# A change to a kernel

A Trainium2 kernel in Tile. Each change is traced through the code before it is run; then its result is given, and at the end why.

## The inputs

From the reference program:

~~~python
D_MODEL = 1024
BATCH = 1
SEQ = 256
DEPTH = 1
HEAD_DIM = 64
N_ATTN_HEADS = (D_MODEL // 2) // HEAD_DIM
ATTN_WIDTH = N_ATTN_HEADS * HEAD_DIM
MOBA_BLOCK = 256
MOBA_TOPK = 3
Q_CHUNK = 128
SGU_WIDTH = D_MODEL // 2
N_SGU_GROUPS = 8
SGU_GROUP_DIM = SGU_WIDTH // N_SGU_GROUPS
SGU_CHUNK = 128
D_FF = 4 * D_MODEL
N_MOD = 6
IN_WIDTH = 3 * ATTN_WIDTH + 2 * SGU_WIDTH + 2 * D_MODEL
EPS = 1e-6
kernel_name = "hybrid_moba_gmlp_adaln_block"
_first_inputs = setup_inputs
_narrow_inputs = setup_inputs
_drawn_inputs = setup_inputs
def setup_inputs(seed: int = 0) -> dict:
    key = jax.random.key(seed)
    ks = jax.random.split(key, 16)
    f32 = jnp.float32
    nrm = lambda k, shape, s: jax.random.normal(k, shape, f32) * s
    return {
        "x": nrm(ks[0], (BATCH, SEQ, D_MODEL), 1.0),
        "c": nrm(ks[1], (BATCH, D_MODEL), 1.0),
        "w_ada": nrm(ks[2], (DEPTH, D_MODEL, N_MOD * D_MODEL), 0.5 * D_MODEL ** -0.5),
        "b_ada": nrm(ks[3], (DEPTH, N_MOD * D_MODEL), 0.01),
        "g_mix": 1.0 + nrm(ks[4], (DEPTH, D_MODEL), 0.01),
        "w_in": nrm(ks[5], (DEPTH, D_MODEL, IN_WIDTH), D_MODEL ** -0.5),
        "w_proj_attn": nrm(ks[6], (DEPTH, ATTN_WIDTH, D_MODEL), ATTN_WIDTH ** -0.5),
        "g_sgu": 1.0 + nrm(ks[7], (DEPTH, SGU_WIDTH), 0.01),
        "w_sgu": nrm(ks[8], (DEPTH, N_SGU_GROUPS, SGU_CHUNK, SGU_CHUNK), SGU_CHUNK ** -0.5),
        "b_sgu": 1.0 + nrm(ks[9], (DEPTH, N_SGU_GROUPS, SGU_CHUNK), 0.01),
        "w_proj_sgu": nrm(ks[10], (DEPTH, SGU_WIDTH, D_MODEL), SGU_WIDTH ** -0.5),
        "w_out": nrm(ks[11], (DEPTH, D_MODEL, D_MODEL), D_MODEL ** -0.5),
        "g_ffn": 1.0 + nrm(ks[12], (DEPTH, D_MODEL), 0.01),
        "w_ff1": nrm(ks[13], (DEPTH, D_MODEL, D_FF), D_MODEL ** -0.5),
        "w_ff2": nrm(ks[14], (DEPTH, D_FF, D_MODEL), D_FF ** -0.5),
        "g_final": 1.0 + nrm(ks[15], (D_MODEL,), 0.01),
    }
def setup_inputs(seed=0):
    import zlib
    import numpy as np
    out = dict(_first_inputs(seed))
    spreads = {}
    factors = {'b_ada': 3.749, 'g_mix': 8.0, 'g_sgu': 8.0, 'b_sgu': 8.0, 'g_ffn': 8.0, 'g_final': 5.676}
    for name, (base, spread) in spreads.items():
        noise = np.random.default_rng([zlib.crc32(name.encode()), seed]).standard_normal(out[name].shape)
        drawn = base * np.exp(spread * noise) if base else spread * noise
        out[name] = jnp.asarray(drawn.astype(out[name].dtype))
    for name, factor in factors.items():
        out[name] = (out[name] * factor).astype(out[name].dtype)
    return out
def setup_inputs(seed=0):
    out = dict(_narrow_inputs(seed))
    wider = {'g_sgu': 10.09, 'b_sgu': 7.06, 'g_ffn': 6.21, 'g_final': 6.26}
    for name, times in wider.items():
        mean = out[name].mean()
        out[name] = (mean + times * (out[name] - mean)).astype(out[name].dtype)
    return out
def setup_inputs(seed=0):
    import zlib
    import numpy as np
    out = dict(_drawn_inputs(seed))
    spreads = {}
    factors = {}
    for name, (base, spread) in spreads.items():
        noise = np.random.default_rng([zlib.crc32(name.encode()), seed]).standard_normal(out[name].shape)
        drawn = base * np.exp(spread * noise) if base else spread * noise
        out[name] = jnp.asarray(drawn.astype(out[name].dtype))
    for name, factor in factors.items():
        out[name] = (out[name] * factor).astype(out[name].dtype)
    return out
~~~

## The kernel

This version passes the check below.

~~~python
from contextlib import ExitStack
import numpy as np
import concourse.bass as bass
import concourse.tile as tile
from concourse import mybir
from concourse.masks import make_identity
from concourse._compat import with_exitstack
F32 = mybir.dt.float32
F32R = mybir.dt.float32r
BF16 = mybir.dt.bfloat16
AF = mybir.ActivationFunctionType
ALU = mybir.AluOpType
AX = mybir.AxisListType
P = 128
S = 256
D = 1024
KT = D // P
NH = 8
DH = 64
NP = NH // 2
DFF = 4096
NU = DFF // 256
EPS = 1e-6
NEG = -3.0e38
SHIFT1, SCALE1, GATE1, SHIFT2, SCALE2, GATE2 = (8 * i for i in range(6))
G_MIX, G_FFN, G_FIN, G_SGU = 48, 56, 64, 72
C_COL = 76
NCOL = 84
class InOrder:
    def __init__(self, tc, engine):
        self.tc, self.engine, self.pinned = tc, engine, True
    def __getattr__(self, name):
        op = getattr(self.engine, name)
        pin = self.tc.keep_in_program_order if self.pinned else (lambda i: i)
        return lambda *a, **k: pin(op(*a, **k))
@with_exitstack
def block_kernel(ctx, tc, xT, cols, wsguT, bsgu, w_a1, w_1, w_a, w_m, w_f, out):
    nc = tc.nc
    PE, DVE, ACT = (InOrder(tc, e) for e in (nc.tensor, nc.vector, nc.scalar))
    const = ctx.enter_context(tc.tile_pool(name="const", bufs=1))
    act = ctx.enter_context(tc.tile_pool(name="act", bufs=1))
    wk = ctx.enter_context(tc.tile_pool(name="wk", bufs=2))
    raws = ctx.enter_context(tc.tile_pool(name="raws", bufs=5))
    his = ctx.enter_context(tc.tile_pool(name="his", bufs=4))
    los = ctx.enter_context(tc.tile_pool(name="los", bufs=3))
    ps = ctx.enter_context(tc.tile_pool(name="ps", bufs=8, space=bass.MemoryType.PSUM))
    def bank():
        return ps.tile([P, 512], F32, name="bank", tag="bank")
    def load(src, pieces=1):
        t = raws.tile([P, 2048], F32, name="raw", tag="raw")
        n = 2048 // pieces
        for i in range(pieces):
            nc.sync.dma_start(out=t[:, n * i:n * i + n], in_=src[:, n * i:n * i + n])
        return t
    def mm3(out, wh, wl, ah, al, first, last, **kw):
        PE.matmul(out=out, lhsT=wh, rhs=ah, start=first, stop=False, **kw)
        PE.matmul(out=out, lhsT=wh, rhs=al, start=False, stop=False, **kw)
        PE.matmul(out=out, lhsT=wl, rhs=ah, start=False, stop=last, **kw)
    cols_sb = const.tile([P, NCOL], F32, name="cols_sb")
    nc.sync.dma_start(out=cols_sb, in_=cols)
    x_sb = act.tile([P, KT, S], F32, name="x_sb")
    for i in range(2):
        nc.sync.dma_start(out=x_sb[:, 4 * i:4 * i + 4], in_=xT[:, 4 * i:4 * i + 4])
    ada = {0: load(w_a1[0], 2)}
    wraw = {0: load(w_1[0], 4)}
    ada[1] = load(w_a1[1])
    wraw[1] = load(w_1[1], 2)
    idle = wk.tile([P, 12 * P], BF16, name="idle", tag="pt")[:, 0:512]
    DVE.memset(idle, 0.0)
    idle_ps = bank()
    def spin(n):
        for _ in range(n):
            PE.matmul(out=idle_ps, lhsT=idle[:, 0:P], rhs=idle, start=True, stop=True)
    ones = const.tile([P, P], F32, name="ones")
    DVE.memset(ones, 1.0)
    nhalf = const.tile([P, 2], F32, name="nhalf")
    DVE.memset(nhalf, -0.5)
    ident = const.tile([P, P], F32, name="ident")
    make_identity(nc, ident)
    maskf = const.tile([P, 2, P], F32, name="maskf", tag="m1")
    DVE.memset(maskf, 0.0)
    nc.gpsimd.affine_select(
        out=maskf, in_=maskf, pattern=[[0, 2], [-1, P]], compare_op=ALU.is_ge,
        fill=NEG, base=0, channel_multiplier=1)
    eps = const.tile([P, 1], F32, name="eps")
    DVE.memset(eps, EPS)
    def sums(o, sq, first, last):
        for t in range(2):
            PE.matmul(out=o[:, t:t + 1], lhsT=sq[:, P * t:P * t + P], rhs=ones[:, 0:1], start=first and t == 0,
                      stop=last, skip_group_check=t == 1)
    def rstd(o, n):
        ms = wk.tile([P, 2], F32, name="ms", tag="ms")
        ACT.activation(out=ms, in_=o[:, 0:2], func=AF.Identity, scale=1.0 / n, bias=eps)
        rs = wk.tile([P, 2], F32, name="rs", tag="rs")
        nc.gpsimd.tensor_tensor(out=rs, in0=ms, in1=nhalf, op=ALU.pow)
        return rs
    def spread(rs):
        rp = bank()
        for t in range(2):
            PE.matmul(out=rp[:, P * t:P * t + P], lhsT=rs[:, t:t + 1].broadcast_to([P, P]), rhs=ident,
                      start=t == 0, stop=True, skip_group_check=t == 1)
        return rp
    c_col = cols_sb[:, C_COL:C_COL + KT]
    cs = const.tile([P, KT], F32, name="cs")
    ACT.activation(out=cs, in_=c_col, func=AF.Tanh, scale=0.5)
    DVE.scalar_tensor_tensor(out=cs, in0=cs, scalar=1.0, in1=c_col, op0=ALU.add, op1=ALU.mult)
    csb = const.tile([P, D], F32, name="csb")
    cps = [bank(), bank()]
    for kt in range(KT):
        w = slice(P * (kt % 4), P * (kt % 4) + P)
        PE.matmul(out=cps[kt // 4][:, w], lhsT=cs[:, kt:kt + 1].broadcast_to([P, P]), rhs=ident,
                  start=kt % 4 == 0, stop=True, skip_group_check=kt % 4 > 0)
    ss = bank()
    sqs = [act.tile([P, 2, S], F32, name="sq", tag=t) for t in ("q1", "q2", "o1", "o2")]
    for i in range(4):
        ACT.activation(out=sqs[i], in_=x_sb[:, 2 * i:2 * i + 2], func=AF.Square)
        if i:
            DVE.tensor_tensor(out=sqs[0], in0=sqs[0], in1=sqs[i], op=ALU.add)
    DVE.tensor_tensor(out=sqs[0][:, 0], in0=sqs[0][:, 0], in1=sqs[0][:, 1], op=ALU.add)
    sums(ss, sqs[0][:, 0], True, True)
    for i in range(2):
        ACT.copy(out=csb[:, 512 * i:512 * i + 512], in_=cps[i])
    spin(4)
    rs1 = rstd(ss, D)
    identb = const.tile([P, P], BF16, name="identb")
    mask = const.tile([P, 2, P], BF16, name="mask")
    acol = const.tile([P, 2, KT], F32, name="acol")
    bcol = const.tile([P, 2, KT], F32, name="bcol")
    gcol = const.tile([P, 2, KT], F32, name="gcol")
    pre = const.tile([P, 2, KT], F32, name="pre")
    for n, (sc, g) in enumerate(((SCALE1, G_MIX), (SCALE2, G_FFN))):
        DVE.scalar_tensor_tensor(
            out=pre[:, n], in0=cols_sb[:, sc:sc + KT], scalar=1.0, in1=cols_sb[:, g:g + KT],
            op0=ALU.add, op1=ALU.mult)
    def dot(raw, i):
        junk = wk.tile([P, D], BF16, name="junk", tag="t512b")
        acc = wk.tile([P, 1], F32, name="acc", tag="acc", bufs=4)
        DVE.scalar_tensor_tensor(
            out=junk, in0=raw[:, D * i:D * i + D], scalar=0.5, in1=csb, op0=ALU.mult, op1=ALU.mult, accum_out=acc)
        return acc
    def column(acc, part, kt):
        n = part // GATE2 if part in (GATE1, GATE2) else part // SHIFT2
        at = slice(kt, kt + 1)
        b = cols_sb[:, part + kt:part + kt + 1]
        if part in (SCALE1, SCALE2):
            g = (G_MIX, G_FFN)[n]
            DVE.scalar_tensor_tensor(out=acol[:, n, at], in0=acc, scalar=cols_sb[:, g + kt:g + kt + 1],
                                     in1=pre[:, n, at], op0=ALU.mult, op1=ALU.add)
        elif part in (SHIFT1, SHIFT2):
            DVE.tensor_tensor(out=bcol[:, n, at], in0=acc, in1=b, op=ALU.add)
        else:
            DVE.tensor_scalar(out=gcol[:, n, at], in0=acc, scalar1=b, scalar2=(0.5, 1.0)[n],
                              op0=ALU.add, op1=ALU.mult)
    NM = 18
    AT = (0, 2, 3, 4, 5, 6, 7, 8, 9, 10, 15, 16)
    stream = []
    for n in range(NM):
        stream.append(("w", n, w_m[n]))
        if n in AT:
            stream.append(("a", AT.index(n), w_a[(0, 4, 1, 5, 2, 6, 3, 7, 8, 9, 10, 11)[AT.index(n)]]))
    order = [0, 2, 4]
    for u in range(NU - 1):
        order.append(2 * u + 1)
        if u + 3 < NU:
            order.append(2 * (u + 3))
    order.append(2 * NU - 1)
    for i, k in enumerate(order):
        stream.append(("w", NM + i, w_f[k]))
        if i in (4, 8, 12, 16):
            stream.append(("a", 12 + i // 4 - 1, w_a[12 + i // 4 - 1]))
    raw_of = {}
    parts = {}
    def pieces(n):
        return (4, 2)[n] if n < 2 else 1
    def fetch(kind, n):
        while (kind, n) not in raw_of:
            k, m, src = stream.pop(0)
            raw_of[k, m] = load(src, pieces(m) if k == "w" else 1)
        return raw_of.pop((kind, n))
    his_of = {}
    def high(n):
        if n < NM + 2 * NU:
            raw = fetch("w", n)
            hi = his.tile([P, 2048], F32R, name="whi", tag="whi")
            m = 2048 // pieces(n)
            for i in range(pieces(n)):
                ACT.copy(out=hi[:, m * i:m * i + m], in_=raw[:, m * i:m * i + m])
            his_of[n] = raw, hi
    def low(n):
        if n < NM + 2 * NU:
            raw, hi = his_of.pop(n)
            lo = los.tile([P, 2048], F32R, name="wlo", tag="wlo")
            m = 2048 // pieces(n)
            for i in range(pieces(n)):
                w = slice(m * i, m * i + m)
                DVE.tensor_tensor(out=lo[:, w], in0=raw[:, w], in1=hi[:, w].bitcast(F32), op=ALU.subtract)
            parts[n] = hi, lo
    def prepare(n):
        low(n)
        high(n + 2)
    def ada_dots(m, half):
        i = (0, 4, 1, 5, 2, 6, 3, 7, 8, 9, 10, 11, 12, 13, 14, 15)[m]
        if half == 0:
            raw_of["d", m] = fetch("a", m)
        raw = raw_of["d", m]
        column(dot(raw, half), (SCALE2, GATE1, SHIFT2, GATE2)[i // 4], 2 * (i % 4) + half)
    hh = act.tile([P, KT, S], F32R, name="hh", tag="b1")
    hl = act.tile([P, KT, S], F32R, name="hl", tag="b2")
    rb1 = wk.tile([P, S], F32, name="rb1", tag="sqa", bufs=1)
    xn = act.tile([P, KT, S + 2], F32, name="xn", tag="b3")
    wsg = const.tile([P, 8, P], F32, name="wsg", tag="c4")
    bsg = const.tile([P, NP, P], F32, name="bsg")
    for kt in range(KT):
        if kt + 2 < KT:
            ada[kt + 2] = load(w_a1[kt + 2], 2 if kt + 2 == KT - 1 else 1)
            wraw[kt + 2] = load(w_1[kt + 2], 4 if kt + 2 == KT - 1 else 2)
        raw, w_raw = ada.pop(kt), wraw.pop(kt)
        np_ = 4 if kt in (0, KT - 1) else 2
        wh = his.tile([P, 2048], F32R, name="whi", tag="whi")
        wl = los.tile([P, 2048], F32R, name="wlo", tag="wlo")
        hf = wk.tile([P, S], F32, name="hf", tag="hf", bufs=2)
        wp = [slice(2048 // np_ * i, 2048 // np_ * (i + 1)) for i in range(np_)]
        def w_hi(i):
            ACT.copy(out=wh[:, wp[i]], in_=w_raw[:, wp[i]])
        def w_lo(i):
            DVE.tensor_tensor(out=wl[:, wp[i]], in0=w_raw[:, wp[i]], in1=wh[:, wp[i]].bitcast(F32), op=ALU.subtract)
        def cols_ab():
            column(da, SCALE1, kt)
            column(db, SHIFT1, kt)
        def h_hi():
            a, b = acol[:, 0, kt:kt + 1], bcol[:, 0, kt:kt + 1]
            ACT.activation(out=hh[:, kt], in_=xn[:, kt, 0:S], func=AF.Identity, scale=a, bias=b)
            DVE.tensor_scalar(out=hf, in0=xn[:, kt, 0:S], scalar1=a, scalar2=b, op0=ALU.mult, op1=ALU.add)
        def h_lo():
            DVE.tensor_tensor(out=hl[:, kt], in0=hf, in1=hh[:, kt].bitcast(F32), op=ALU.subtract)
        da, db = dot(raw, 0), dot(raw, 1)
        if kt == 0:
            for i in range(3):
                w_hi(i)
            cols_ab()
            rp = spread(rs1)
            spin(4)
            DVE.tensor_tensor(out=xn[:, 0, 0:S], in0=x_sb[:, 0], in1=rp[:, 0:S], op=ALU.mult)
            h_hi()
            w_lo(0)
            ACT.copy(out=rb1, in_=rp[:, 0:S])
            for i in range(1, KT):
                nc.gpsimd.tensor_tensor(out=xn[:, i, 0:S], in0=x_sb[:, i], in1=rb1, op=ALU.mult)
            w_lo(1)
            h_lo()
            w_lo(2)
            w_hi(3)
            w_lo(3)
            qk_ps = [bank() for _ in range(4)]
            vv_ps = [[bank() for _ in range(2)] for _ in range(2)]
        else:
            w_hi(0)
            cols_ab()
            h_hi()
            w_lo(0)
            w_hi(1)
            h_lo()
            for i in range(1, np_):
                w_lo(i)
                if i + 1 < np_:
                    w_hi(i + 1)
        f, l = kt == 0, kt == KT - 1
        for ft in range(8):
            o = qk_ps[ft // 2][:, S * (ft % 2):S * (ft % 2) + S]
            w = slice(P * ft, P * ft + P)
            mm3(o, wh[:, w], wl[:, w], hh[:, kt], hl[:, kt], f and ft % 2 == 0, l,
                skip_group_check=ft % 2 == 1)
        for n in range(2):
            w = slice(1024 + 512 * n, 1536 + 512 * n)
            for t in range(2):
                tk = slice(P * t, P * t + P)
                o = vv_ps[n][t]
                PE.matmul(out=o, lhsT=hh[:, kt, tk], rhs=wh[:, w], start=f, stop=False)
                PE.matmul(out=o, lhsT=hl[:, kt, tk], rhs=wh[:, w], start=False, stop=False)
                PE.matmul(out=o, lhsT=hh[:, kt, tk], rhs=wl[:, w], start=False, stop=l)
    PE.pinned = DVE.pinned = ACT.pinned = False
    high(0)
    low(0)
    DVE.tensor_copy(out=identb, in_=ident)
    DVE.tensor_copy(out=mask, in_=maskf)
    qT = act.tile([P, NP, S], F32, name="qT", tag="q1")
    kT = act.tile([P, NP, S], F32, name="kT", tag="q2")
    for j in range(2):
        ACT.activation(out=qT[:, 2 * j:2 * j + 2], in_=qk_ps[j], func=AF.Copy, scale=DH ** -0.5)
    for j in range(2):
        ACT.copy(out=kT[:, 2 * j:2 * j + 2], in_=qk_ps[2 + j])
    high(1)
    low(1)
    high(2)
    high(3)
    v_sb = act.tile([P, 2, 512], F32, name="v_sb")
    vs_sb = act.tile([P, 2, 512], F32, name="vs_sb")
    vss = const.tile([P, 2], F32, name="vss")
    for t in range(2):
        ACT.copy(out=v_sb[:, t], in_=vv_ps[0][t])
    for t in range(2):
        ACT.activation(out=vs_sb[:, t], in_=vv_ps[1][t], func=AF.Gelu_apprx_tanh)
    for t in range(2):
        vj = wk.tile([P, 512], F32, name="vj", tag="t512a")
        ACT.activation(out=vj, in_=vs_sb[:, t], func=AF.Square, accum_out=vss[:, t:t + 1])
    u_sb = act.tile([P, NP, S], F32, name="u_sb", tag="u1")
    ga_sb = act.tile([P, KT, S + 2], F32, name="ga_sb", tag="b3")
    gb_sb = act.tile([P, KT, S + 2], F32, name="gb_sb", tag="b4")
    oh = act.tile([P, NP, S], F32R, name="oh", tag="o1")
    ol = act.tile([P, NP, S], F32R, name="ol", tag="o2")
    yh = act.tile([P, NP, S], F32R, name="yh", tag="q1")
    yl = act.tile([P, NP, S], F32R, name="yl", tag="q2")
    def wide(n, ah, al, nk, base=0):
        wh, wl = parts[n]
        o = bank()
        for ko in range(nk):
            for i in range(2):
                w = slice(base + 256 * ko + P * i, base + 256 * ko + P * i + P)
                mm3(o[:, S * i:S * i + S], wh[:, w], wl[:, w], ah[:, ko], al[:, ko],
                    ko == 0 and i == 0, ko == nk - 1, skip_group_check=i == 1)
        return o
    def attn_scores(j):
        banks = [bank(), bank()]
        for i in range(2):
            r = slice(DH * i, DH * i + DH)
            b = banks[i]
            PE.matmul(out=b[:, 0:S], lhsT=qT[r, j, P:S], rhs=kT[r, j, :], start=True, stop=False,
                      skip_group_check=True)
        for i in range(2):
            r = slice(DH * i, DH * i + DH)
            b = banks[i]
            PE.matmul(out=b[:, S:S + P], lhsT=qT[r, j, 0:P], rhs=kT[r, j, 0:P], start=False, stop=False,
                      skip_group_check=True)
        for b in banks:
            PE.matmul(out=b[:, P:S + P], lhsT=identb, rhs=mask, start=False, stop=True, skip_group_check=True)
        return banks
    def attn_exp(banks):
        pr = wk.tile([P, 2, 3 * P], F32, name="pr", tag="pr", bufs=3)
        sm = wk.tile([P, 2, 2], F32, name="sm", tag="sm", bufs=2)
        for i in range(2):
            b = banks[i]
            mx = wk.tile([P, 2], F32, name="mx", tag="mx", bufs=4)
            DVE.tensor_reduce(out=mx[:, 0:1], in_=b[:, 0:S], axis=AX.X, op=ALU.max, negate=True)
            DVE.tensor_reduce(out=mx[:, 1:2], in_=b[:, S:S + P], axis=AX.X, op=ALU.max, negate=True)
            ACT.activation(out=pr[:, i, 0:S], in_=b[:, 0:S], func=AF.Exp, bias=mx[:, 0:1],
                           accum_out=sm[:, i, 0:1])
            ACT.activation(out=pr[:, i, S:S + P], in_=b[:, S:S + P], func=AF.Exp, bias=mx[:, 1:2],
                           accum_out=sm[:, i, 1:2])
        return pr, sm
    def attn_norm(pr, sm):
        rc = wk.tile([P, 2, 2], F32, name="rc", tag="rc", bufs=2)
        DVE.reciprocal(out=rc, in_=sm)
        for i in range(2):
            ACT.activation(out=pr[:, i, 0:S], in_=pr[:, i, 0:S], func=AF.Copy, scale=rc[:, i, 0:1])
            ACT.activation(out=pr[:, i, S:S + P], in_=pr[:, i, S:S + P], func=AF.Copy, scale=rc[:, i, 1:2])
    def attn_turn(pr):
        pt = wk.tile([P, 2, 3 * P], F32, name="pt", tag="pt")
        for i in range(2):
            b = bank()
            PE.transpose(out=b[:, 0:P], in_=pr[:, i, S:S + P], identity=ident)
            PE.transpose(out=b[:, P:S], in_=pr[:, i, 0:P], identity=ident)
            PE.transpose(out=b[:, S:S + P], in_=pr[:, i, P:S], identity=ident)
            ACT.copy(out=pt[:, i], in_=b[:, 0:3 * P])
        return pt
    def attn_out(j, pt):
        o = bank()
        for k in range(2):
            for i in range(2):
                r = slice(DH * i, DH * i + DH)
                w = slice(DH * (2 * j + i), DH * (2 * j + i) + DH)
                if k == 0:
                    PE.matmul(out=o[r, 0:S], lhsT=v_sb[:, 0, w], rhs=pt[:, i, 0:S], start=True, stop=False)
                else:
                    PE.matmul(out=o[r, P:S], lhsT=v_sb[:, 1, w], rhs=pt[:, i, S:S + P], start=False, stop=True)
        ACT.copy(out=oh[:, j], in_=o[:, 0:S])
        return o
    def attn_low(j, o):
        DVE.tensor_tensor(out=ol[:, j], in0=o[:, 0:S], in1=oh[:, j].bitcast(F32), op=ALU.subtract)
    def sgu_z(j):
        o = bank()
        for t in range(2):
            for i in range(2):
                g = 2 * j + i
                PE.matmul(out=o[DH * i:DH * i + DH, P * t:P * t + P], lhsT=vs_sb[:, t, DH * g:DH * g + DH],
                          rhs=wsg[:, g], start=t == 0, stop=True, skip_group_check=t == 1)
        return o
    def sgu_gate(j, o):
        y = wk.tile([P, S], F32, name="y", tag="hf")
        DVE.scalar_tensor_tensor(
            out=y.rearrange("p (c t) -> p c t", c=2), in0=o[:, 0:S].rearrange("p (c t) -> p c t", c=2),
            scalar=cols_sb[:, G_SGU + j:G_SGU + j + 1], in1=bsg[:, j:j + 1].broadcast_to([P, 2, P]),
            op0=ALU.mult, op1=ALU.add)
        DVE.tensor_tensor(out=y, in0=y, in1=u_sb[:, j], op=ALU.mult)
        ACT.copy(out=yh[:, j], in_=y)
        return y
    def sgu_low(j, y):
        DVE.tensor_tensor(out=yl[:, j], in0=y, in1=yh[:, j].bitcast(F32), op=ALU.subtract)
    sc, ex, tp, po, zo = {}, {}, {}, {}, {}
    A0, S0, TD, OD = 1, 5, 2, 3
    for n in range(10):
        j = n - A0
        if 0 <= j < NP:
            sc[j] = attn_scores(j)
        if 0 <= j - TD < NP:
            tp[j - TD] = attn_turn(ex.pop(j - TD)[0])
        if 0 <= j - OD < NP:
            po[j - OD] = attn_out(j - OD, tp.pop(j - OD))
        if n == 0:
            nc.sync.dma_start(out=wsg, in_=wsguT)
            for i in range(2):
                nc.sync.dma_start(
                    out=bsg[64 * i:64 * i + 64],
                    in_=bass.AP(tensor=bsgu.tensor, offset=128 * i, ap=[[0, 64], [256, NP], [1, P]]))
            nc.gpsimd.affine_select(
                out=wsg, in_=wsg, pattern=[[0, 8], [1, P]], compare_op=ALU.is_ge,
                fill=0.0, base=0, channel_multiplier=-1)
        z = n - S0
        if 0 <= z < NP:
            zo[z] = sgu_z(z)
        if n in AT:
            ada_dots(AT.index(n), 0)
        if 0 <= j < NP:
            ex[j] = attn_exp(sc.pop(j))
        prepare(n + 2)
        o = wide(n, hh, hl, KT)
        if n == 0:
            vms = const.tile([P, 2], F32, name="vms")
            DVE.tensor_scalar(out=vms, in0=vss, scalar1=1.0 / 512, scalar2=EPS, op0=ALU.mult, op1=ALU.add)
            vrs = const.tile([P, 2], F32, name="vrs")
            nc.gpsimd.tensor_tensor(out=vrs, in0=vms, in1=nhalf, op=ALU.pow)
            for t in range(2):
                ACT.activation(out=vs_sb[:, t], in_=vs_sb[:, t], func=AF.Copy, scale=vrs[:, t:t + 1])
        if 0 <= j < NP:
            attn_norm(*ex[j])
        if 0 <= z < NP:
            y = sgu_gate(z, zo.pop(z))
        if n in AT:
            ada_dots(AT.index(n), 1)
        if 0 <= j - OD < NP:
            attn_low(j - OD, po.pop(j - OD))
        if 0 <= z < NP:
            sgu_low(z, y)
        m = n - 2
        if n < 2:
            dst, func, scale = u_sb[:, 2 * n:2 * n + 2], AF.Gelu_apprx_tanh, 1.0
        else:
            dst, func, scale = (ga_sb, gb_sb)[m // 4][:, 2 * (m % 4):2 * (m % 4) + 2, 0:S], AF.Tanh, 0.5
        ACT.activation(out=dst, in_=o.rearrange("p (i t) -> p i t", i=2), func=func, scale=scale)
    mh = act.tile([P, KT, S], F32R, name="mh", tag="b1")
    ml = act.tile([P, KT, S], F32R, name="ml", tag="b2")
    for j in range(4):
        n = 10 + j
        prepare(n + 2)
        t = []
        if n in AT:
            ada_dots(AT.index(n), 0)
        for k, (ah, al, g) in enumerate(((oh, ol, ga_sb), (yh, yl, gb_sb))):
            o = wide(n, ah, al, 4, 1024 * k)
            y = wk.tile([P, 2, S], F32, name="yg", tag=f"t512{'ab'[k]}")
            DVE.scalar_tensor_tensor(out=y, in0=g[:, 2 * j:2 * j + 2, 0:S], scalar=1.0,
                                     in1=o.rearrange("p (i t) -> p i t", i=2), op0=ALU.add, op1=ALU.mult)
            t.append(y)
            if k == 0 and n in AT:
                ada_dots(AT.index(n), 1)
        DVE.tensor_tensor(out=t[0], in0=t[0], in1=t[1], op=ALU.add)
        js = slice(2 * j, 2 * j + 2)
        ACT.copy(out=mh[:, js], in_=t[0])
        DVE.tensor_tensor(out=ml[:, js], in0=t[0], in1=mh[:, js].bitcast(F32), op=ALU.subtract)
    ZW = S + 2
    zh = act.tile([P, KT, ZW], F32R, name="zh", tag="b3")
    zl = act.tile([P, KT, ZW], F32R, name="zl", tag="b4")
    zero = const.tile([P, KT], F32, name="zero")
    nc.gpsimd.memset(zero, 0.0)
    sq2 = wk.tile([P, S], F32, name="sq2", tag="sqa", bufs=1)
    for j in range(4):
        n = 14 + j
        prepare(n + 2)
        if n in AT:
            ada_dots(AT.index(n), 0)
            ada_dots(AT.index(n), 1)
        o = wide(n, mh, ml, KT)
        if j == 3:
            ACT.copy(out=zh[:, :, S + 1], in_=zero)
            ACT.copy(out=zl[:, :, S + 1], in_=zero)
            ACT.copy(out=zh[:, :, S], in_=bcol[:, 1])
            DVE.tensor_tensor(out=zl[:, :, S], in0=bcol[:, 1], in1=zh[:, :, S].bitcast(F32), op=ALU.subtract)
        fts = (2 * j, 2 * j + 1)
        for ft in fts:
            i = ft % 2
            DVE.scalar_tensor_tensor(
                out=x_sb[:, ft], in0=o[:, S * i:S * i + S], scalar=gcol[:, 0, ft:ft + 1], in1=x_sb[:, ft],
                op0=ALU.mult, op1=ALU.add)
            ACT.activation(out=zh[:, ft, 0:S], in_=x_sb[:, ft], func=AF.Copy, scale=acol[:, 1, ft:ft + 1])
        sqp = wk.tile([P, 2, S], F32, name="sqp", tag="t512a")
        ACT.activation(out=sqp, in_=x_sb[:, 2 * j:2 * j + 2], func=AF.Square)
        for ft in fts:
            DVE.scalar_tensor_tensor(
                out=zl[:, ft, 0:S], in0=x_sb[:, ft], scalar=acol[:, 1, ft:ft + 1],
                in1=zh[:, ft, 0:S].bitcast(F32), op0=ALU.mult, op1=ALU.subtract)
        if j == 0:
            DVE.tensor_tensor(out=sq2, in0=sqp[:, 0], in1=sqp[:, 1], op=ALU.add)
        else:
            for i in range(2):
                DVE.tensor_tensor(out=sq2, in0=sq2, in1=sqp[:, i], op=ALU.add)
    rb2 = const.tile([P, S], F32, name="rb2", tag="m1")
    slot = NM
    def ff1(n, half=None):
        wh, wl = parts[n]
        o = [bank(), bank()]
        for ko in range(KT):
            for i in range(2):
                w = slice(256 * ko + P * i, 256 * ko + P * i + P)
                mm3(o[i][:, 0:ZW], wh[:, w], wl[:, w], zh[:, ko], zl[:, ko], ko == 0, ko == KT - 1)
            if ko == 3 and half:
                half()
        return o
    def relu2(o):
        r = wk.tile([P, 2, S], F32, name="r", tag="t512a")
        bw = wk.tile([P, 2], F32, name="bw", tag="bw")
        r2 = wk.tile([P, 2, S], F32, name="r2", tag="t512b")
        fh = wk.tile([P, 6 * P], F32R, name="fh", tag="pr", bufs=3)[:, 0:512].rearrange("p (i t) -> p i t", i=2)
        for i in range(2):
            DVE.tensor_copy(out=bw[:, i:i + 1], in_=o[i][:, S:S + 1])
            DVE.tensor_tensor(out=r[:, i], in0=o[i][:, 0:S], in1=rb2, op=ALU.mult)
        for i in range(2):
            ACT.activation(out=r[:, i], in_=r[:, i], func=AF.Relu, bias=bw[:, i:i + 1])
        ACT.activation(out=r2, in_=r, func=AF.Square)
        ACT.copy(out=fh, in_=r2)
        return r2, fh
    def relu2_low(r2, fh):
        fl = wk.tile([P, 6 * P], F32R, name="fl", tag="pt")[:, 0:512].rearrange("p (i t) -> p i t", i=2)
        DVE.tensor_tensor(out=fl, in0=r2, in1=fh.bitcast(F32), op=ALU.subtract)
        return fh, fl
    acc = []
    def ff2(n, fts, wp, a, first, last):
        wh, wl = wp
        fh, fl = a
        if not acc:
            acc.extend(bank() for _ in range(4))
        for ft in fts:
            o = acc[ft // 2][:, S * (ft % 2):S * (ft % 2) + S]
            for i in range(2):
                w = slice(1024 * i + P * ft, 1024 * i + P * ft + P)
                mm3(o, wh[:, w], wl[:, w], fh[:, i], fl[:, i], first and i == 0 and ft % 2 == 0,
                    last and i == 1, skip_group_check=ft % 2 == 1)
    f = {}
    a = {}
    ss2 = bank()
    def spread2():
        rp = spread(rs2)
        ACT.copy(out=rb2, in_=rp[:, 0:S])
    prepare(slot + 2)
    f[0] = ff1(slot)
    sums(ss2, sq2, True, True)
    rs2 = rstd(ss2, D)
    slot += 1
    prepare(slot + 2)
    f[1] = ff1(slot, spread2)
    a[0] = relu2(f.pop(0))
    slot += 1
    prepare(slot + 2)
    a[1] = relu2(f.pop(1))
    a[0] = relu2_low(*a[0])
    f[2] = ff1(slot)
    slot += 1
    for n in range(NU - 2):
        prepare(slot + 2)
        a[n + 1] = relu2_low(*a[n + 1])
        if n in (1, 3, 5, 7):
            ada_dots(12 + n // 2, 0)
        ff2(n, range(KT), parts[slot], a.pop(n), n == 0, False)
        a[n + 2] = relu2(f.pop(n + 2))
        slot += 1
        if n + 3 < NU:
            prepare(slot + 2)
            if n in (1, 3, 5, 7):
                ada_dots(12 + n // 2, 1)
            f[n + 3] = ff1(slot)
            slot += 1
    a[NU - 1] = relu2_low(*a[NU - 1])
    PE.pinned = DVE.pinned = ACT.pinned = True
    sq3 = act.tile([P, 2, S], F32, name="sq3", tag="u1")
    yg = act.tile([P, KT, S], F32, name="yg", tag="b1")
    ss3 = bank()
    sqs = []
    for j in range(4):
        fts = (2 * j, 2 * j + 1)
        for n in (NU - 2, NU - 1):
            ff2(n, fts, parts[slot + n - NU + 2], a[n], False, n == NU - 1)
        sq = sq3 if j == 0 else wk.tile([P, 2, S], F32, name="sqt", tag="t512a")
        for i, ft in enumerate(fts):
            DVE.scalar_tensor_tensor(out=x_sb[:, ft], in0=acc[j][:, S * i:S * i + S], scalar=gcol[:, 1, ft:ft + 1],
                                     in1=x_sb[:, ft], op0=ALU.mult, op1=ALU.add)
            if j == 3:
                ACT.activation(out=sq[:, i], in_=x_sb[:, ft], func=AF.Square)
        if j < 3:
            ACT.activation(out=sq, in_=x_sb[:, 2 * j:2 * j + 2], func=AF.Square)
            if j:
                DVE.tensor_tensor(out=sq3, in0=sq3, in1=sq, op=ALU.add)
            if j == 2:
                nc.gpsimd.tensor_tensor(out=sq3[:, 0], in0=sq3[:, 0], in1=sq3[:, 1], op=ALU.add)
        for ft in fts:
            g = cols_sb[:, G_FIN + ft:G_FIN + ft + 1]
            if j < 3:
                ACT.activation(out=yg[:, ft], in_=x_sb[:, ft], func=AF.Copy, scale=g)
            else:
                DVE.tensor_scalar(out=yg[:, ft], in0=x_sb[:, ft], scalar1=g, scalar2=None, op0=ALU.mult)
    ob = [[bank() for _ in range(2)] for _ in range(2)]
    def turn(ft):
        for t in range(2):
            PE.transpose(out=ob[t][ft // 4][:, P * (ft % 4):P * (ft % 4) + P], in_=yg[:, ft, P * t:P * t + P],
                         identity=ident)
    for ft in range(4):
        turn(ft)
    for q, first, last in ((sq3[:, 0], True, False), (sq[:, 0], False, False), (sq[:, 1], False, True)):
        sums(ss3, q, first, last)
    for ft in range(4, KT):
        turn(ft)
    rs3 = rstd(ss3, D)
    ys = act.tile([P, 2, D], F32, name="ys", tag="b2")
    for h in range(2):
        for t in range(2):
            y = ys[:, t, 512 * h:512 * h + 512]
            if t == 0:
                ACT.activation(out=y, in_=ob[t][h], func=AF.Copy, scale=rs3[:, t:t + 1])
            else:
                DVE.tensor_scalar(out=y, in0=ob[t][h], scalar1=rs3[:, t:t + 1], scalar2=None, op0=ALU.mult)
            nc.sync.dma_start(out=out[t][:, 512 * h:512 * h + 512], in_=y)
def _ko(w, cols):
    k, n = w.shape
    return w.reshape(k // P, P, n // cols, cols).transpose(2, 1, 0, 3).reshape(n // cols, P, (k // P) * cols)
def kernel(**inputs):
    import concourse.bacc as bacc
    from concourse.bass_utils import run_bass_kernel_spmd
    a = {k: np.asarray(v) for k, v in inputs.items()}
    wada = a["w_ada"][0].T.reshape(6, KT, P, D)
    win = a["w_in"][0]
    pair = lambda i, j: np.stack([wada[i], wada[j]], axis=2).reshape(KT, P, 2 * D)
    two = lambda i: wada[i].reshape(4, 2, P, D).transpose(0, 2, 1, 3).reshape(4, P, 2 * D)
    colv = [a["b_ada"][0].reshape(48, P), a["g_mix"][0].reshape(8, P), a["g_ffn"][0].reshape(8, P),
            a["g_final"].reshape(8, P), a["g_sgu"][0].reshape(4, P), a["c"].reshape(8, P)]
    wf1 = _ko(a["w_ff1"][0], 256)
    wf2 = a["w_ff2"][0].reshape(NU, 2, P, D).transpose(0, 2, 1, 3).reshape(NU, P, 2 * D)
    ins = {
        "xT": a["x"][0].T.reshape(KT, P, S).transpose(1, 0, 2),
        "cols": np.concatenate(colv, axis=0).T,
        "wsguT": a["w_sgu"][0].transpose(2, 0, 1),
        "bsgu": a["b_sgu"][0],
        "w_a1": pair(1, 0),
        "w_1": np.concatenate([win[:, 0:1536], win[:, 2048:2560]], axis=1).reshape(KT, P, 2048),
        "w_a": np.concatenate([two(i) for i in (4, 2, 3, 5)], axis=0),
        "w_m": np.concatenate([
            _ko(win[:, 1536:2048], 256), _ko(win[:, 2560:4608], 256),
            np.concatenate([_ko(a["w_proj_attn"][0], 256), _ko(a["w_proj_sgu"][0], 256)], axis=2),
            _ko(a["w_out"][0], 256)], axis=0),
        "w_f": np.stack([wf1, wf2], axis=1).reshape(2 * NU, P, 2048),
    }
    nc = bacc.Bacc("TRN2", target_bir_lowering=False, num_devices=1)
    arrays, args = {}, []
    for name, v in ins.items():
        v = np.ascontiguousarray(v)
        arrays[f"in_{name}"] = v
        args.append(nc.dram_tensor(f"in_{name}", v.shape, mybir.dt.from_np(v.dtype), kind="ExternalInput").ap())
    args.append(nc.dram_tensor("out_0_dram", (2, P, D), F32, kind="ExternalOutput").ap())
    with tile.TileContext(nc) as tc:
        block_kernel(tc, *args)
    r = run_bass_kernel_spmd(nc, [arrays], core_ids=[0])
    return np.asarray(r.results[0]["out_0_dram"]).reshape(1, S, D)
~~~

## The check

Each version is built for the chip and then run in the instruction-level simulator with its race detector on. The run must end, and the outputs must be finite and agree with the reference within bounds. A version can fail by a data race, a semaphore race, a deadlock, NaN or inf, wrong values, a read of memory that it has not written, or a refusal by the build. The simulator fills memory that was never written with NaN and refuses most reads of bytes that still belong to an earlier tile. Tile gives a tile its slot at its first write; tiles of one tag take their slots in the order in which the code first writes them, while other ready work may be reordered; a deadlock over slots is found when the kernel is built. The race detector takes semaphore waits and drains, with what follows from them, as order. Queue order serves between TensorE's matmuls and transposes, except in the row-tile case below; on another engine it does not order a compute instruction's write after an earlier compute instruction's read, whatever the distance. It also counts as data races, when nothing orders them, two engines on one PSUM bank and 32-partition quadrant, reads included; two matmuls from different row tiles of one tiling mode into one bank and quadrant; and two Pool instructions in which different Q7 cores both read or both write the same 16 partitions, the cores being counted from each operand's start partition. A wait on an engine's compute instruction covers its earlier compute instructions. Most reads of SBUF or PSUM bytes last written under another tensor's name are refused, padding included.

## Change 1, to the kernel above

~~~diff
--- before.py
+++ after.py
@@ -34,7 +34,7 @@
         pin = self.tc.keep_in_program_order if self.pinned else (lambda i: i)
         return lambda *a, **k: pin(op(*a, **k))
 @with_exitstack
-def block_kernel(ctx, tc, xT, cols, wsguT, bsgu, w_a1, w_1, w_a, w_m, w_f, out):
+def block_kernel(ctx, tc, x, xT, cols, wsguT, bsgu, w_a1, w_1, w_a, w_m, w_f, out):
     nc = tc.nc
     PE, DVE, ACT = (InOrder(tc, e) for e in (nc.tensor, nc.vector, nc.scalar))
     const = ctx.enter_context(tc.tile_pool(name="const", bufs=1))
@@ -58,13 +58,15 @@
         PE.matmul(out=out, lhsT=wl, rhs=ah, start=False, stop=last, **kw)
     cols_sb = const.tile([P, NCOL], F32, name="cols_sb")
     nc.sync.dma_start(out=cols_sb, in_=cols)
+    xt = act.tile([P, 2, D], F32, name="xt", tag="b4")
+    for t in range(2):
+        nc.sync.dma_start(out=xt[:, t], in_=x[t])
     x_sb = act.tile([P, KT, S], F32, name="x_sb")
-    for i in range(2):
-        nc.sync.dma_start(out=x_sb[:, 4 * i:4 * i + 4], in_=xT[:, 4 * i:4 * i + 4])
     ada = {0: load(w_a1[0], 2)}
     wraw = {0: load(w_1[0], 4)}
     ada[1] = load(w_a1[1])
     wraw[1] = load(w_1[1], 2)
+    ada[2] = load(w_a1[2])
     idle = wk.tile([P, 12 * P], BF16, name="idle", tag="pt")[:, 0:512]
     DVE.memset(idle, 0.0)
     idle_ps = bank()
@@ -100,6 +102,8 @@
             PE.matmul(out=rp[:, P * t:P * t + P], lhsT=rs[:, t:t + 1].broadcast_to([P, P]), rhs=ident,
                       start=t == 0, stop=True, skip_group_check=t == 1)
         return rp
+    rs1 = const.tile([P, 2], F32, name="rs1")
+    nc.gpsimd.tensor_tensor(out=rs1, in0=ones[:, 0:2], in1=nhalf, op=ALU.pow)
     c_col = cols_sb[:, C_COL:C_COL + KT]
     cs = const.tile([P, KT], F32, name="cs")
     ACT.activation(out=cs, in_=c_col, func=AF.Tanh, scale=0.5)
@@ -110,18 +114,24 @@
         w = slice(P * (kt % 4), P * (kt % 4) + P)
         PE.matmul(out=cps[kt // 4][:, w], lhsT=cs[:, kt:kt + 1].broadcast_to([P, P]), rhs=ident,
                   start=kt % 4 == 0, stop=True, skip_group_check=kt % 4 > 0)
-    ss = bank()
-    sqs = [act.tile([P, 2, S], F32, name="sq", tag=t) for t in ("q1", "q2", "o1", "o2")]
-    for i in range(4):
-        ACT.activation(out=sqs[i], in_=x_sb[:, 2 * i:2 * i + 2], func=AF.Square)
-        if i:
-            DVE.tensor_tensor(out=sqs[0], in0=sqs[0], in1=sqs[i], op=ALU.add)
-    DVE.tensor_tensor(out=sqs[0][:, 0], in0=sqs[0][:, 0], in1=sqs[0][:, 1], op=ALU.add)
-    sums(ss, sqs[0][:, 0], True, True)
+    spin(8)
     for i in range(2):
-        ACT.copy(out=csb[:, 512 * i:512 * i + 512], in_=cps[i])
-    spin(4)
-    rs1 = rstd(ss, D)
+        DVE.tensor_copy(out=csb[:, 512 * i:512 * i + 512], in_=cps[i])
+    ms1 = const.tile([P, 2], F32, name="ms1")
+    for t in range(2):
+        sq = act.tile([P, D], F32, name="sq", tag=("q1", "q2")[t])
+        ACT.activation(out=sq, in_=xt[:, t], func=AF.Square, scale=D ** -0.5, accum_out=ms1[:, t:t + 1])
+        nc.gpsimd.tensor_scalar(out=rs1[:, t:t + 1], in0=ms1[:, t:t + 1], scalar1=EPS, scalar2=-0.5,
+                                op0=ALU.add, op1=ALU.pow)
+    DVE.tensor_scalar(out=xt[:, 0], in0=xt[:, 0], scalar1=rs1[:, 0:1], scalar2=None, op0=ALU.mult)
+    for w in (slice(0, P), slice(P, D)):
+        ACT.activation(out=xt[:, 1, w], in_=xt[:, 1, w], func=AF.Copy, scale=rs1[:, 1:2])
+    xps = [bank() for _ in range(4)]
+    for t in range(2):
+        for kt in range(KT):
+            at = S * (kt % 2) + P * t
+            PE.transpose(out=xps[kt // 2][:, at:at + P], in_=xt[:, t, P * kt:P * kt + P], identity=ident)
+    spin(6)
     identb = const.tile([P, P], BF16, name="identb")
     mask = const.tile([P, 2, P], BF16, name="mask")
     acol = const.tile([P, 2, KT], F32, name="acol")
@@ -144,10 +154,17 @@
         b = cols_sb[:, part + kt:part + kt + 1]
         if part in (SCALE1, SCALE2):
             g = (G_MIX, G_FFN)[n]
-            DVE.scalar_tensor_tensor(out=acol[:, n, at], in0=acc, scalar=cols_sb[:, g + kt:g + kt + 1],
-                                     in1=pre[:, n, at], op0=ALU.mult, op1=ALU.add)
+            b = pre[:, n, at]
+            g = cols_sb[:, (G_MIX, G_FFN)[n] + kt:(G_MIX, G_FFN)[n] + kt + 1]
+            if n == 0:
+                ACT.activation(out=acol[:, n, at], in_=acc, func=AF.Identity, scale=g, bias=b)
+            else:
+                DVE.scalar_tensor_tensor(out=acol[:, n, at], in0=acc, scalar=g, in1=b, op0=ALU.mult, op1=ALU.add)
         elif part in (SHIFT1, SHIFT2):
-            DVE.tensor_tensor(out=bcol[:, n, at], in0=acc, in1=b, op=ALU.add)
+            if n == 0:
+                ACT.activation(out=bcol[:, n, at], in_=acc, func=AF.Identity, bias=b)
+            else:
+                DVE.tensor_tensor(out=bcol[:, n, at], in0=acc, in1=b, op=ALU.add)
         else:
             DVE.tensor_scalar(out=gcol[:, n, at], in0=acc, scalar1=b, scalar2=(0.5, 1.0)[n],
                               op0=ALU.add, op1=ALU.mult)
@@ -206,78 +223,73 @@
         column(dot(raw, half), (SCALE2, GATE1, SHIFT2, GATE2)[i // 4], 2 * (i % 4) + half)
     hh = act.tile([P, KT, S], F32R, name="hh", tag="b1")
     hl = act.tile([P, KT, S], F32R, name="hl", tag="b2")
-    rb1 = wk.tile([P, S], F32, name="rb1", tag="sqa", bufs=1)
-    xn = act.tile([P, KT, S + 2], F32, name="xn", tag="b3")
+    xn = act.tile([P, KT, S], F32, name="xn", tag="b3")
     wsg = const.tile([P, 8, P], F32, name="wsg", tag="c4")
     bsg = const.tile([P, NP, P], F32, name="bsg")
+    qk_ps = [bank() for _ in range(4)]
+    vv_ps = [[bank() for _ in range(2)] for _ in range(2)]
     for kt in range(KT):
+        f, l = kt == 0, kt == KT - 1
         if kt + 2 < KT:
-            ada[kt + 2] = load(w_a1[kt + 2], 2 if kt + 2 == KT - 1 else 1)
+            if kt:
+                ada[kt + 2] = load(w_a1[kt + 2], 2 if kt + 2 == KT - 1 else 1)
             wraw[kt + 2] = load(w_1[kt + 2], 4 if kt + 2 == KT - 1 else 2)
         raw, w_raw = ada.pop(kt), wraw.pop(kt)
-        np_ = 4 if kt in (0, KT - 1) else 2
+        np_ = 4 if f or l else 2
         wh = his.tile([P, 2048], F32R, name="whi", tag="whi")
         wl = los.tile([P, 2048], F32R, name="wlo", tag="wlo")
         hf = wk.tile([P, S], F32, name="hf", tag="hf", bufs=2)
         wp = [slice(2048 // np_ * i, 2048 // np_ * (i + 1)) for i in range(np_)]
+        xk = xps[0][:, 0:S] if f else xn[:, kt]
+        a, b = acol[:, 0, kt:kt + 1], bcol[:, 0, kt:kt + 1]
         def w_hi(i):
             ACT.copy(out=wh[:, wp[i]], in_=w_raw[:, wp[i]])
         def w_lo(i):
             DVE.tensor_tensor(out=wl[:, wp[i]], in0=w_raw[:, wp[i]], in1=wh[:, wp[i]].bitcast(F32), op=ALU.subtract)
-        def cols_ab():
+        def keep(i):
+            ACT.copy(out=xn[:, 2 * i:2 * i + 2], in_=xps[i].rearrange("p (i t) -> p i t", i=2))
+        da = dot(raw, 0)
+        if f:
             column(da, SCALE1, kt)
-            column(db, SHIFT1, kt)
-        def h_hi():
-            a, b = acol[:, 0, kt:kt + 1], bcol[:, 0, kt:kt + 1]
-            ACT.activation(out=hh[:, kt], in_=xn[:, kt, 0:S], func=AF.Identity, scale=a, bias=b)
-            DVE.tensor_scalar(out=hf, in0=xn[:, kt, 0:S], scalar1=a, scalar2=b, op0=ALU.mult, op1=ALU.add)
-        def h_lo():
-            DVE.tensor_tensor(out=hl[:, kt], in0=hf, in1=hh[:, kt].bitcast(F32), op=ALU.subtract)
-        da, db = dot(raw, 0), dot(raw, 1)
-        if kt == 0:
-            for i in range(3):
-                w_hi(i)
-            cols_ab()
-            rp = spread(rs1)
-            spin(4)
-            DVE.tensor_tensor(out=xn[:, 0, 0:S], in0=x_sb[:, 0], in1=rp[:, 0:S], op=ALU.mult)
-            h_hi()
+        db = dot(raw, 1)
+        w_hi(0)
+        if not f:
+            column(da, SCALE1, kt)
+        column(db, SHIFT1, kt)
+        ACT.activation(out=hh[:, kt], in_=xk, func=AF.Identity, scale=a, bias=b)
+        if f:
+            DVE.tensor_scalar(out=hf, in0=xk, scalar1=a, scalar2=b, op0=ALU.mult, op1=ALU.add)
+        else:
+            ACT.activation(out=hf, in_=xk, func=AF.Identity, scale=a, bias=b)
             w_lo(0)
-            ACT.copy(out=rb1, in_=rp[:, 0:S])
-            for i in range(1, KT):
-                nc.gpsimd.tensor_tensor(out=xn[:, i, 0:S], in0=x_sb[:, i], in1=rb1, op=ALU.mult)
-            w_lo(1)
-            h_lo()
+        w_hi(1)
+        DVE.tensor_tensor(out=hl[:, kt], in0=hf, in1=hh[:, kt].bitcast(F32), op=ALU.subtract)
+        if f:
+            w_lo(0)
+        w_lo(1)
+        if np_ == 4:
+            w_hi(2)
             w_lo(2)
+            if f:
+                keep(0)
+                keep(1)
             w_hi(3)
             w_lo(3)
-            qk_ps = [bank() for _ in range(4)]
-            vv_ps = [[bank() for _ in range(2)] for _ in range(2)]
-        else:
-            w_hi(0)
-            cols_ab()
-            h_hi()
-            w_lo(0)
-            w_hi(1)
-            h_lo()
-            for i in range(1, np_):
-                w_lo(i)
-                if i + 1 < np_:
-                    w_hi(i + 1)
-        f, l = kt == 0, kt == KT - 1
-        for ft in range(8):
-            o = qk_ps[ft // 2][:, S * (ft % 2):S * (ft % 2) + S]
-            w = slice(P * ft, P * ft + P)
-            mm3(o, wh[:, w], wl[:, w], hh[:, kt], hl[:, kt], f and ft % 2 == 0, l,
-                skip_group_check=ft % 2 == 1)
+            if f:
+                keep(2)
+                keep(3)
+        for fts in (range(0, 4), range(4, 8)) if np_ == 4 else (range(0, 8),):
+            for p, (w, h) in enumerate(((wh, hh), (wh, hl), (wl, hh))):
+                for ft in fts:
+                    PE.matmul(out=qk_ps[ft // 2][:, S * (ft % 2):S * (ft % 2) + S], lhsT=w[:, P * ft:P * ft + P],
+                              rhs=h[:, kt], start=f and p == 0 and ft % 2 == 0, stop=l and p == 2,
+                              skip_group_check=ft % 2 == 1)
         for n in range(2):
-            w = slice(1024 + 512 * n, 1536 + 512 * n)
-            for t in range(2):
-                tk = slice(P * t, P * t + P)
-                o = vv_ps[n][t]
-                PE.matmul(out=o, lhsT=hh[:, kt, tk], rhs=wh[:, w], start=f, stop=False)
-                PE.matmul(out=o, lhsT=hl[:, kt, tk], rhs=wh[:, w], start=False, stop=False)
-                PE.matmul(out=o, lhsT=hh[:, kt, tk], rhs=wl[:, w], start=False, stop=l)
+            c = slice(1024 + 512 * n, 1536 + 512 * n)
+            for p, (h, w) in enumerate(((hh, wh), (hl, wh), (hh, wl))):
+                for t in range(2):
+                    PE.matmul(out=vv_ps[n][t], lhsT=h[:, kt, P * t:P * t + P], rhs=w[:, c],
+                              start=f and p == 0, stop=l and p == 2)
     PE.pinned = DVE.pinned = ACT.pinned = False
     high(0)
     low(0)
@@ -407,6 +419,7 @@
             po[j - OD] = attn_out(j - OD, tp.pop(j - OD))
         if n == 0:
             nc.sync.dma_start(out=wsg, in_=wsguT)
+            nc.sync.dma_start(out=x_sb, in_=xT)
             for i in range(2):
                 nc.sync.dma_start(
                     out=bsg[64 * i:64 * i + 64],
@@ -642,6 +655,7 @@
     wf1 = _ko(a["w_ff1"][0], 256)
     wf2 = a["w_ff2"][0].reshape(NU, 2, P, D).transpose(0, 2, 1, 3).reshape(NU, P, 2 * D)
     ins = {
+        "x": a["x"][0].reshape(2, P, D),
         "xT": a["x"][0].T.reshape(KT, P, S).transpose(1, 0, 2),
         "cols": np.concatenate(colv, axis=0).T,
         "wsguT": a["w_sgu"][0].transpose(2, 0, 1),
~~~

### Trace

1. The hunks, in order.
- New argument `x`, shape (2,128,1024).
- New tile `xt` [P,2,D] f32, tag `b4`, two DMAs; the early `x_sb` DMAs go; `ada[2]` becomes the fifth early `raw` load.
- `rs1` becomes a const tile [P,2], first written by a Pool `pow`.
- The `ss`/`sqs` block goes. `csb` copies move to DVE; `ms1` comes from ACT Square with `accum_out`; a Pool `tensor_scalar` (add, pow) writes `rs1`; `xt` is scaled in place; 16 transposes fill four banks `xps`.
- `column` with n == 0 moves to ACT for SCALE1 and SHIFT1.
- The kt loop: `rb1` goes, `xn` shrinks to [P,KT,S] and is filled by `keep`; `qk_ps`, `vv_ps` are declared before the loop; matmuls are reordered by pass p.
- The `x_sb` DMA moves to n == 0 of the attention loop.
- The host adds `"x"` first in `ins`.

2. Arguments. `ins` starts x, xT, cols, as does the signature. `x[t]` is [128,1024] with tokens on partitions, the shape of `xt[:, t]`.

3. Tags and space. `xt` is 2·1024·4 = 8192 B; `b4` is sized by `gb_sb` at 8·258·4 = 8256 B. `sq` is 4096 B, equal to `qT` and `kT` in `q1`, `q2`. `xt` is last read by the transposes and `gb_sb` is first written at n = 6. `ms1` and `rs1` add two padded tiny tiles. SBUF growth is negligible.

4. Can five `raw` slots deadlock? ada0, w0, ada1, w1, ada2 fill them. At kt=0, w2 needs ada0, freed after the two `dot` calls, which read it and `csb`. At kt=1, ada3 takes w0's slot (freed after `w_lo(3)` of kt=0) and w3 takes ada1's (the dots of kt=1). At kt=3, ada5 takes w2's and w5 takes ada3's. At kt=5, ada7 takes w4's and w7 takes ada5's. Every load waits on readers whose own data was loaded earlier, so no cycle forms.

5. Can eight banks deadlock? `idle_ps`, two `cps` and four `xps` make seven. `idle_ps` ends at `spin(6)`, `cps` at the DVE copies. `qk_ps[0..3]` can take the eighth bank plus those three. `vv_ps` needs the four `xps` banks, freed by `keep(0..3)`, the `hh` activation and the DVE `hf` read. All of these precede the matmuls in program order and depend on transposes issued earlier on PE. Eight accumulators then hold eight banks until the loop ends, and no other bank is requested in between.

6. The statistic. Square with `scale=D ** -0.5` gives (x/32)², summed over 1024 columns: the mean square per token. Column t of `ms1` is written before the Pool read of that column. (ms + EPS)^−0.5 is the old `rstd`. `rs1[:, 0:1]` scales `xt[:, 0]`; `rs1[:, 1:2]` scales `xt[:, 1]` over 0:128 and 128:1024, which covers the row. The in-place writes follow the Square reads through tile dependencies that Tile turns into waits, as does the second Pool write of `rs1` over the first. All Pool operands start at partition 0, so the same Q7 core serves the same partitions.

7. Transpose layout. `at = S * (kt % 2) + P * t`: (t0,kt0) bank 0 columns 0:128, (t0,kt1) 256:384, (t1,kt0) 128:256, (t1,kt7) bank 3 384:512. Every bank is fully written. The Trainium skill, "PSUM — Partial Sum Buffer", states that a first-flagged write clears bits and not data, so four non-accumulating transposes in one bank keep each other's output. `keep(i)` reads it as (i t) into `xn[:, 2i:2i+2]`, feature block by token, the layout the old `xn` had. `xps[0][:, 0:S]` is block 0.

8. Two engines on `xps[0]`. ACT reads it for `hh[:, 0]` and `keep(0)`; DVE reads it for `hf`. All three are accesses to one tile, and Tile serializes two engines on one bank of a tensor. The DVE instruction has one PSUM tensor input; `a` and `b` are SBUF pointer scalars of one dtype. From kt=1, `xk = xn[:, kt]`, written by the `keep` calls of kt=0.

9. `column` on ACT. Identity computes scale·in + bias: g·acc + pre and acc + b, the old formulas. n is `8 // 24 = 0` for SCALE1 and 0 for SHIFT1; SCALE2 gives 32 // 24 = 1 and stays on DVE. Both columns are written before the `hh` activation in each branch.

10. Weight pieces. kt=0: hi 0,1,2,3 and lo 0,1,2,3, each lo after its hi. kt=3 (two pieces): `w_hi(0)`, `w_lo(0)`, `w_hi(1)`, `w_lo(1)`. kt=7: `w_lo(0)` in the else branch, then 1, 2, 3. No piece is skipped. Pinned orders: ACT `w_hi(1)` needs only a DMA, DVE `hl` needs ACT instructions earlier in program order.

11. Start flags. kt=0, fts 0..3, p=0: ft0 starts bank 0, ft1 finds cleared bits and overwrites columns 256:512, ft2 starts bank 1, ft3 overwrites. Passes 1 and 2 accumulate. fts 4..7 repeat this on banks 2, 3. No second start reaches a bank. `vv_ps[n][t]` starts once, at f and p == 0. The three products wh·hh, wh·hl, wl·hh are those of `mm3`.

12. `x_sb`. With the squares and the `xn` products gone, its first read is `in1=x_sb[:, ft]` at n = 14, long after the whole-tile DMA at n == 0. Its tag is its own, so the DMA waits for no slot.

13. Is the new Pool instruction legal? `nc.gpsimd.tensor_scalar(... scalar1=EPS, scalar2=-0.5, op0=ALU.add, op1=ALU.pow)` has SBUF f32 operands, which Pool may touch. The operator is the open point: the Trainium skill does not say which instruction forms accept `pow`. The printed lines show that every earlier power, in `rstd` and for `vrs`, is a Pool `tensor_tensor` against the tile `nhalf`, with the epsilon added by a separate ACT or DVE instruction on a latency-critical path. That tile serves no purpose where the fused scalar form is accepted. This is the only instruction-operator pair in the diff without a precedent in the kernel, and no line closes it.

14. Weighing. Slots, banks, flags, layouts and first writes all close on quoted lines, so races, deadlock, unwritten reads and wrong values are unlikely. The riskiest memory access, ACT and DVE on `xps[0]`, is closed by their sharing one tile. What remains is step 13, whose evidence is indirect but which would be met at build time, before anything runs. The forecast is a refusal of `pow` in the Pool `tensor_scalar`; should that form be accepted, the version is expected to pass.

Verdict before the run: the build refuses it (chance of passing: 38 in 100).

### Result

The version was refused by the build.

~~~text
AssertionError: tensor_scalar on nc.gpsimd: op0=add and op1=pow must each be one of bypass, add, subtract, mult, max, min, is_equal, is_gt, is_ge, is_le, is_lt, the Pool engine's TENSOR_SCALAR op set (neuron-cc: NCC_IXCG966 "Instruction engine check failed (Pool)"; a bit-vector op pair is a Vector-engine-only form there, NCC_IBIR766). not_equal and the bit-vector ops run on nc.vector.tensor_scalar; divide, pow, mod and abs_max on neither engine's tensor_scalar
  line 680, in kernel: block_kernel(tc, *args)
  line 124, in block_kernel: nc.gpsimd.tensor_scalar(out=rs1[:, t:t + 1], in0=ms1[:, t:t + 1], scalar1=EPS, scalar2=-0.5,
~~~

## Trying a fix

Step 13 found it: line 124 asks Pool's `tensor_scalar` for op0=add and op1=pow, and the message admits add but not pow, on either engine's form. The repair splits it: DVE adds EPS into `ms1`, Pool raises by `nhalf` through `tensor_tensor`.

~~~diff
--- before.py
+++ after.py
@@ -122,6 +122,6 @@
         sq = act.tile([P, D], F32, name="sq", tag=("q1", "q2")[t])
         ACT.activation(out=sq, in_=xt[:, t], func=AF.Square, scale=D ** -0.5, accum_out=ms1[:, t:t + 1])
-        nc.gpsimd.tensor_scalar(out=rs1[:, t:t + 1], in0=ms1[:, t:t + 1], scalar1=EPS, scalar2=-0.5,
-                                op0=ALU.add, op1=ALU.pow)
+        DVE.tensor_scalar(out=ms1[:, t:t + 1], in0=ms1[:, t:t + 1], scalar1=EPS, scalar2=None, op0=ALU.add)
+        nc.gpsimd.tensor_tensor(out=rs1[:, t:t + 1], in0=ms1[:, t:t + 1], in1=nhalf[:, t:t + 1], op=ALU.pow)
     DVE.tensor_scalar(out=xt[:, 0], in0=xt[:, 0], scalar1=rs1[:, 0:1], scalar2=None, op0=ALU.mult)
     for w in (slice(0, P), slice(P, D)):
~~~

Both forms have precedents: `tensor_scalar` with `scalar2=None` on DVE and `tensor_tensor` with `pow` on Pool, so the refusal should go. No tile is added. The pinned DVE add waits only for the ACT square of its column and precedes the scaling of `xt`, so no cycle forms. The values stay (ms + EPS)^-0.5. The remaining risk is a second fault in the rewritten loop, hidden by the early refusal; the slot and bank counts make that less likely. Chance of passing: 82 in 100.

The patched version passed the check.

The passing run confirms that the split form builds and that the rest of the change passes the check; the patched version was not run on a chip. The patch cures the fault. "waits only for the ACT square of its column" is false: both adds are pinned behind the DVE `csb` copies. The second add also precedes the scaling of `xt[:, 0]` in the pinned DVE order, so that scaling now comes after the second Square too. ACT Identity with `bias=eps`, as in `rstd`, is another place to add.

## Why change 1 failed

The rule comes from the message: both operators of a Pool `tensor_scalar` must belong to that instruction's op set, whatever the operands. Before the change, `rstd` kept to it: ACT added the epsilon through `bias=eps`, and Pool only raised the result to the power, in a `tensor_tensor` against `nhalf`.

On a chip. The build refuses this version, so no program exists and nothing reaches a chip.

The trace in hindsight. Step 13 decided it: it picked the Pool `tensor_scalar` with `op1=ALU.pow` as the operator form without precedent. It rested on an inference from `nhalf` and the separate epsilon instructions, not on a stated rule; the message supplies the rule. The sizes (8192, 8256, 4096 B), the seven banks of step 5 and the columns of step 7 recount correctly. The patched version keeps the `raw` loads, banks, transposes, start flags and late `x_sb` DMA and passes the check, which bears out the outcomes of steps 4, 5, 7, 8, 10, 11 and 12 in the simulator. No second fault showed.

To carry over. When a change writes or fuses a `tensor_scalar`, check each operator against the op set of that instruction on its engine. Here `pow` is refused in `tensor_scalar` on both Pool and VectorE, while the Pool `tensor_tensor` against a constant tile builds.
